# A change to a kernel

A Trainium2 kernel in raw Bass. Each change is traced through the code before it is run; then its result is given, and at the end why.

## The inputs

From the reference program:

~~~python
D_MODEL = 1024
BATCH = 1
SEQ = 256
DEPTH = 1
HEAD_DIM = 64
BRANCH_WIDTH = D_MODEL // 2
N_BRANCHES = 4
N_HEADS = BRANCH_WIDTH // HEAD_DIM
SSM_HEADS = N_HEADS
SSM_GROUPS = 2
SSM_STATE = 128
SSM_CONV = 4
SSM_CHUNK = 256
SSM_BC = SSM_GROUPS * SSM_STATE
SSM_CONV_DIM = BRANCH_WIDTH + 2 * SSM_BC
MOBA_BLOCK = 256
MOBA_TOPK = 3
MOBA_Q_CHUNK = 64
FOX_Q_BLOCK = 128
SWA_WINDOW = 128
SWA_KV_HEADS = 2
REL_BUCKETS = 32
REL_MAX_EXACT = REL_BUCKETS // 2
REL_MAX_DISTANCE = 1024
N_BIAS_HEADS = 2 * N_HEADS
D_FF = 256 * math.ceil(8 * D_MODEL / 3 / 256)
NORM_EPS = 1e-6
SPLIT_SIZES = (
    BRANCH_WIDTH,
    SSM_CONV_DIM,
    SSM_HEADS,
    3 * BRANCH_WIDTH,
    3 * BRANCH_WIDTH,
    N_HEADS,
    BRANCH_WIDTH,
    2 * SWA_KV_HEADS * HEAD_DIM,
    N_BRANCHES * D_MODEL,
)
D_IN_PROJ = sum(SPLIT_SIZES)
SPLIT_POINTS = [int(v) for v in np.cumsum(SPLIT_SIZES)[:-1]]
D_CONV = 1024
CONV_WIDTH = 31
RWKV_HEAD = 64
RWKV_HEADS = D_MODEL // RWKV_HEAD
def setup_inputs(seed=0):
    out = dict(first_inputs(seed))
    for name, value in second_inputs(seed + 1).items():
        if name != "x":
            out[name + "_2"] = value
    return out
def setup_inputs(seed=0):
    import zlib
    import numpy as np
    out = dict(_drawn_inputs(seed))
    spreads = {}
    factors = {'conv_b': 4.322,
     'sinks': 4.054,
     'ada_b_2': 8.0,
     'conv_b_2': 8.0,
     'conv_ln_g_2': 6.812,
     'conv_ln_b_2': 64.0,
     'rwkv_w2_2': 8.0,
     'rwkv_a0_2': 8.0,
     'rwkv_k_k_2': 18.558,
     'rwkv_k_a_2': 6.25,
     'rwkv_gn_g_2': 4.464,
     'rwkv_gn_b_2': 59.559}
    for name, (base, spread) in spreads.items():
        noise = np.random.default_rng([zlib.crc32(name.encode()), seed]).standard_normal(out[name].shape)
        drawn = base * np.exp(spread * noise) if base else spread * noise
        out[name] = jnp.asarray(drawn.astype(out[name].dtype))
    for name, factor in factors.items():
        out[name] = (out[name] * factor).astype(out[name].dtype)
    return out
~~~

## The kernel

This version passes the check below. Parts that the changes do not touch are left out, as marked.

~~~python
import math
from contextlib import ExitStack
import numpy as np
import concourse.bass as bass
from concourse import mybir
F32 = mybir.dt.float32
ACT = mybir.ActivationFunctionType
ALU = mybir.AluOpType
AX = mybir.AxisListType
T = 256
D = 1024
P = 128
KT = D // P
TT = T // P
W = 512
HD = 64
NH = W // HD
PAIRS = NH // 2
N_BR = 4
GROUPS = 2
D_FF = 2816
FF_TILES = D_FF // P
# ... lines 23 to 38 left out
def columns(*fields):
    at, out = 0, {}
# ... lines 41 to 44 left out
PCOL, NPCOL = columns(("norm_mix", KT), ("norm_ffn", KT), ("norm_final", KT), ("norm_g", KT),
# ... lines 46 to 49 left out
RCOL, NRCOL = columns(("dt_bias", NH), ("forget_bias", NH), ("a_log", NH), ("sinks", NH))
CCOL, NCCOL = columns(("ident", P), ("flip", P), ("upper", P), ("ones", P), ("upper2", P),
# ... lines 52 to 55 left out
NKEPT = CCOL["onehot"]
NFIRST = CCOL["off_first"]
# ... lines 58 to 97 left out
    def __init__(self, sem, by=1):
        self.sem, self.by, self.n, self.value = sem, by, 0, {}
    def step(self, name):
        self.n += self.by
        assert self.value.get(name, self.n) == self.n, name
        self.value[name] = self.n
        return self.sem, self.by
    def upto(self, name):
        return self.sem, self.value.get(name, 1)
class Dry:
# ... lines 108 to 110 left out
    scalar_tensor_tensor = tensor_reduce = tensor_tensor_reduce = reciprocal = memset = dma_start = nothing
    wait_ge = then_inc = nothing
def build(nc, a, out):
    with ExitStack() as ctx:
        def sb(name, *shape):
            return ctx.enter_context(nc.sbuf_tensor(name, list(shape), F32))
        def tally(name, by=1):
            return Tally(ctx.enter_context(nc.semaphore(name)), by)
        pe, act, dve, pool = (tally("steps_done_by_" + n) for n in ("pe", "act", "dve", "pool"))
# ... lines 120 to 128 stand in the diff
        to_out = tally("stores_to_out", 16)
        cst = sb("cst", P, NKEPT)
        par = sb("par", P, NPCOL)
        row = sb("row", P, NRCOL)
        bank = [ctx.enter_context(nc.psum_tensor(f"bank{n}", [P, 512], F32)) for n in range(8)]
        slots = sb("slots", P, N_SLOTS, D)
        slot = [slots[:, n, :] for n in range(N_SLOTS)]
        hT = sb("hT", P, KT, T)
        x = sb("x", P, TT, D)
# ... lines 138 to 144 stand in the diff
        padA = sb("padA", P, 30 + T)
        conv = sb("conv", P, T)
        th = sb("th", P, T)
        g_dram = nc.dram_tensor("g_scratch", [2 * NH, 3 * P], F32, kind="Internal")
        cum_dram = nc.dram_tensor("cum_scratch", [2 * NH, 3 * P], F32, kind="Internal")
        def C(name, n=P, rows=P, off=0):
            return cst[0:rows, CCOL[name] + off:CCOL[name] + off + n]
        def PC(name, j=0, n=1):
            return par[:, PCOL[name] + j:PCOL[name] + j + n]
        def view3(ap, n):
            return ap.rearrange("p (a b) -> p a b", b=n)
        def half(n):
            return bank[n][:, 0:T]
        ident, flip, ones = C("ident"), C("flip"), C("ones")
        cT = PC("c", 0, KT)
        pad1 = padA[:, 0:CONV1 - 1 + T]
        quarter = [(t, h) for t in range(TT) for h in range(2)]
        ARENA = 30800
        arena = sb("arena", P, ARENA)
        used = [0]
        def carve(*shape, rows=P):
            n = int(np.prod(shape))
            v = arena[0:rows, used[0]:used[0] + n]
            used[0] += n
            assert used[0] <= ARENA, used[0]
            if len(shape) == 2:
                v = v.rearrange("p (a b) -> p a b", a=shape[0])
            elif len(shape) == 3:
                v = v.rearrange("p (a b c) -> p a b c", a=shape[0], b=shape[1])
            return v
        xn = arena[:, 8 * T:8 * T + TT * D].rearrange("p (t d) -> p t d", t=TT)
# ... lines 176 to 186 left out
        cmask = carve(P)
# ... lines 188 to 192 left out
        cst1 = carve(NFIRST - NKEPT)
        cumT = carve(3 * P)
        wdv = carve(KT, P + 2 * NH)
# ... lines 196 to 205 left out
        acb = carve(2, T)
        cm = carve(2, 3 * P)
# ... lines 208 to 211 left out
        dec = [carve(3 * P) for _ in range(2)]
# ... lines 213 to 215 left out
        rsb = carve(T)
        mixT = carve(KT, T)
        tb = [carve(T) for _ in range(N_BR)]
# ... lines 219 to 229 stand in the diff
        rsc = carve(T)
        low_rank = carve(2 * KT, P)
# ... lines 232 to 238 stand in the diff
        XW = {n: carve(T) for n in "rkv"}
        kkr, kk, rn, t1, kp, aT, bT = (carve(T) for _ in range(7))
        lw, en, odd = (carve(T) for _ in range(3))
# ... lines 242 to 244 left out
        Af = [carve(T) for _ in range(2)]
        Rf = [carve(T) for _ in range(3)]
        Nt, Xs, Gs = (carve(CHUNKS, CHUNK) for _ in range(3))
# ... lines 248 to 266 left out
        S = {b: bank[2 + n] for n, b in enumerate("bcd")}
        O = {"b": bank[7][:, 0:T], "c": bank[7][:, T:], "d": bank[6][:, 0:T], "y": bank[6][:, T:]}
        TURN = {"b": bank[5], "c": bank[2], "d": bank[3]}
        NR = 9
        R_, K_, V_, VAL, GATE, OGP, ROG, GCP, GRP = range(NR)
        LAST = R_PAIRS - 1
        NEXT, OWN = (VAL, GATE, K_, R_, V_), (OGP, ROG, GCP, GRP)
# ... lines 274 to 277 left out
        def proj(w, q):
            return half(PLACE[w, q] % 2)
# ... lines 280 to 286 left out
        def cst2_of(name, n=CHUNK, off=0):
            at = CCOL[name] - NFIRST + off
# ... lines 289 to 298 left out
        def project(e, psum, w, rhs, kt=KT):
            for k in range(kt):
                end = e.matmul(psum, w[:, k * P:(k + 1) * P], rhs[:, k, :], start=k == 0, stop=k == kt - 1)
            return end
        def turn_tokens(e, b, src, k):
            for t in range(TT):
                end = e.transpose(bank[b][:, t * P:(t + 1) * P], src[:, t, k * P:(k + 1) * P], ident)
            return end
# ... lines 307 to 310 left out
        def pe_norm(e, tag):
            e.wait_ge(*dve.upto(f"{tag}.xn1"))
            for k in range(KT):
                if k >= 4:
                    e.wait_ge(*dve.upto(f"{tag}.h{k - 4}"))
                turn_tokens(e, k % 4, xn, k).then_inc(*pe.step(f"{tag}.turn{k}"))
# ... lines 317 to 469 left out
        def pe_mix(e):
            e.wait_ge(*dve.upto("ya.sq"))
            e.wait_ge(*act.upto(f"gate7.{PAIRS - 1}"))
            sum_channels(e, half(0), sqs, W // P).then_inc(*pe.step("ya.sum"))
            for m in range(KT):
                for b in (1, 2, 3, 0):
                    e.wait_ge(*in_slot[b].upto(f"wb{b}.{m}"))
                    if m == 0:
                        if b == 1:
                            e.wait_ge(*act.upto(f"yt.d.{PAIRS - 1}"))
                        if b == 0:
                            e.wait_ge(*dve.upto("ya.y3"))
# ... lines 482 to 540 stand in the diff
            return e.matmul(bank[4][:, T:2 * T], lo2[:, j, :], AL, start=True, stop=True)
        def decay_mm(e):
            for t in range(TT):
# ... lines 544 to 546 left out
        def products(e, out, lhs, rhs):
# ... lines 548 to 556 left out
        def projection(e, w, q):
            n = PLACE[w, q]
            e.wait_ge(*in_slot[w].upto(f"rw{w}.{q}"))
            if n > 1:
                before, pair = ORDER[n - 2]
                if before in (OGP, ROG):
                    e.wait_ge(*dve.upto(f"{'og' if before == OGP else 'rg'}.{pair}"))
                else:
                    name = {VAL: "hv", GATE: "cth", R_: "pad.r", K_: "pad.k", V_: "pad.v", GCP: "gc", GRP: "gr"}[before]
                    e.wait_ge(*act.upto(f"{name}.{pair}"))
            for k in range(KT):
                end = e.matmul(proj(w, q), slot[w][:, k * P:(k + 1) * P], hT[:, k, :], start=k == 0, stop=k == KT - 1)
                if k == KT - 1:
                    end.then_inc(*pe.step(f"p{w}.{q}"))
                yield
# ... lines 572 to 583 left out
        def early_output(e, m):
# ... lines 585 to 591 left out
            if m == 2:
                e.wait_ge(*dve.upto("ln.ms"))
            if m == 3:
                e.wait_ge(*act.upto(f"gc.{LAST}"))
                e.wait_ge(*act.upto(f"gr.{LAST}"))
            for k in range(KT - 2):
# ... lines 598 to 606 stand in the diff
            low_rank_mm(e, 0).then_inc(*pe.step("low.0"))
            for _ in projection(e, R_, 0):
                pass
            e.wait_ge(*in_cst2.upto("cst2"))
# ... lines 611 to 613 left out
            e.wait_ge(*dve.upto("kk.sq.0"))
            e.matmul(half(5), C("pair"), rn, start=True, stop=True).then_inc(*pe.step("kk.sum.0"))
# ... lines 616 to 905 left out
        def act_heads(e, i):
# ... lines 907 to 909 left out
            def exps(hh):
                for n, b in enumerate("bcd"):
                    for t in range(TT):
# ... lines 913 to 918 left out
                        e.activation(Lg[hh][:, n, cols], Lg[hh][:, n, cols], ACT.Exp, bias=mx[:, m:m + 1], scale=-1.0,
                                     accum_out=sm[:, m:m + 1]).then_inc(*act.step(f"e.{b}{hh}.{t}.{i}"))
            def turned(b, hh):
                e.wait_ge(*pe.upto(f"t.{b}{hh}.{i}"))
                if i:
                    e.wait_ge(*pe.upto(f"pv.y0d1.{i - 1}"))
                e.activation(PT[hh]["bcd".index(b)], TURN[b][:, 0:3 * P], ACT.Copy).then_inc(*act.step(f"pt.{b}{hh}.{i}"))
# ... lines 926 to 952 left out
            for n, (b, done) in enumerate((("b", "pv.c0b1"), ("c", "pv.c0b1"), ("d", "pv.y0d1"))):
                e.wait_ge(*pe.upto(f"{done}.{i}"))
                e.activation(YT[1 + n][:, i, :], O[b], ACT.Copy, scale=0.5).then_inc(*act.step(f"yt.{b}.{i}"))
            for j in range(4, 8):
                gate(j)
        def act_mix(e):
# ... lines 959 to 1001 stand in the diff
                e.wait_ge(*dve.upto(f"R.{j - 1}"))
            e.activation(lw, bank[4][:, 0:T], ACT.Tanh, scale=0.5).then_inc(*act.step(f"lw.tanh.{j}"))
            e.activation(aT, bank[4][:, T:2 * T], ACT.Tanh, bias=a0h[:, j:j + 1], scale=0.5).then_inc(*act.step(f"a.tanh.{j}"))
        def act_decays(e, j):
            e.wait_ge(*pe.upto(f"cw.{j}"))
            if j == 0:
                e.wait_ge(*pool.upto("ex.first"))
            e.activation(en, bank[4][:, 0:T], ACT.Exp, bias=mid[:, 0:1], scale=-1.0).then_inc(*act.step(f"en.{j}"))
# ... lines 1010 to 1029 left out
        def act_gate(e, q):
# ... lines 1031 to 1033 left out
            e.activation(cth, proj(GATE, q), ACT.Tanh, scale=0.5).then_inc(*act.step(f"cth.{q}"))
        def act_output(e, j):
            e.wait_ge(*pe.upto(f"O{CHUNKS - 1}.{j}"))
            if j:
                e.wait_ge(*dve.upto(f"YR.{j - 1}"))
            e.activation(Oc, half(6), ACT.Copy).then_inc(*act.step(f"Oc.{j}"))
# ... lines 1040 to 1046 stand in the diff
            act_decays(e, 0)
            act_kk(e, 0)
            act_pad(e, "v", V_, 0)
# ... lines 1050 to 1159 left out
        def dve_scales(e, tag, ms, eps):
            e.wait_ge(*ms)
            e.tensor_scalar(stat[:, 2:4], stat[:, 0:2], 1.0 / D, eps, ALU.mult, ALU.add).then_inc(*dve.step(f"{tag}.ms"))
            e.wait_ge(*act.upto(f"{tag}.sd"))
            e.reciprocal(stat[:, 4:6], stat[:, 2:4]).then_inc(*dve.step(f"{tag}.rs"))
            e.wait_ge(*dve.upto(f"{tag}.rs"))
        def dve_norm(e, tag, weight):
            dve_scales(e, tag, act.upto(f"{tag}.sq{TT - 1}"), 1e-6)
            for t in range(TT):
                e.tensor_scalar(xn[:, t, :], x[:, t, :], stat[:, 4 + t:5 + t], None, ALU.mult).then_inc(*dve.step(f"{tag}.xn{t}"))
            for k in range(KT):
                e.wait_ge(*pe.upto(f"{tag}.turn{k}"))
                e.tensor_scalar(hT[:, k, :], half(k % 4), PC(weight, k), None, ALU.mult).then_inc(*dve.step(f"{tag}.h{k}"))
# ... lines 1173 to 1236 left out
        def dve_heads(e, i):
# ... lines 1238 to 1247 left out
            def maxima(hh):
                for n, b in enumerate("bcd"):
# ... lines 1250 to 1255 left out
                    for t, (at, m) in enumerate(((0, P), (P, T))):
                        add = cm[:, hh, at:at + m] if b == "c" else Hk[:, r, T - m:T]
                        k = 6 * hh + 2 * n + t
                        e.tensor_tensor_reduce(out=Lg[hh][:, n, at + t:at + t + m], in0=S[b][:, at:at + m], in1=add, scale=1.0,
                                               scalar=nsink[:, 2 * i + hh:2 * i + hh + 1] if b == "d" else 3e38, op0=ALU.add, op1=ALU.min,
                                               accum_out=mx[:, k:k + 1]).then_inc(*dve.step(f"mx.{b}{hh}{t}.{i}"))
            def weights(hh):
# ... lines 1263 to 1266 left out
                for n, b in enumerate("bcd"):
                    for t in range(TT):
                        at, m = (0, P) if t == 0 else (P + 1, T)
# ... lines 1270 to 1272 left out
            def turned(hh):
                e.wait_ge(*pe.upto(f"t.c{hh}.{i}"))
                if i:
                    e.wait_ge(*pe.upto(f"pv.c0b1.{i - 1}"))
                e.tensor_copy(PT[hh][1], TURN["c"][:, 0:3 * P]).then_inc(*dve.step(f"pt.c{hh}.{i}"))
# ... lines 1278 to 1329 left out
        def dve_mix(e):
# ... lines 1331 to 1341 left out
            for k in range(W // P):
                e.scalar_tensor_tensor(out=YT[0][:, k, :], in0=YT[0][:, k, :], scalar=PC("ssm_norm", k), in1=rsb,
                                       op0=ALU.mult, op1=ALU.mult).then_inc(*dve.step(f"ya.y{k}"))
            for m in range(KT):
                for b in (1, 2, 3, 0):
                    e.wait_ge(*pe.upto(f"br{b}.{m}"))
                    if m and b == 1:
# ... lines 1349 to 1396 stand in the diff
            e.scalar_tensor_tensor(out=low, in0=low, scalar=PC("mu", 24), in1=padz[:, 1:],
                                   op0=ALU.mult, op1=ALU.add).then_inc(*dve.step("lora.s"))
            e.wait_ge(*dve.upto("lora.s"))
            e.wait_ge(*pool.upto("AL.zero"))
            e.tensor_copy(AL[HD:P, :], low[HD:P, :]).then_inc(*dve.step("AL"))
# ... lines 1402 to 1449 left out
        def taps(e, q, lo, hi):
            for n in range(lo, hi):
                w = par[:, PCOL["conv_k"] + q * CONV2 + n:PCOL["conv_k"] + q * CONV2 + n + 1]
                o, src = odd if n % 2 else CU[:, q, :], padA[:, n:n + T]
# ... lines 1454 to 1722 left out
        def pool_heads(e, i):
# ... lines 1724 to 1729 left out
            for hh in range(2):
# ... lines 1731 to 1735 left out
                e.tensor_copy(Lg[hh][:, 2, P:SROW:LOGIT], nsink[:, r:r + 1].to_broadcast([P, 2])).then_inc(*pool.step(f"sink{hh}.{i}"))
        def pool_mix(e, m):
            e.wait_ge(*dve.upto(f"br3.{m}"))
            e.tensor_tensor(tb[2], tb[2], tb[3], ALU.add).then_inc(*pool.step(f"mix23.{m}"))
            e.wait_ge(*dve.upto(f"br0.{m}"))
            e.tensor_tensor(tb[0], tb[0], tb[1], ALU.add).then_inc(*pool.step(f"mix01.{m}"))
# ... lines 1742 to 1750 stand in the diff
            e.memset(padA[:, :], 0.0).then_inc(*pool.step("pad2.zero"))
            for n in "krv":
                e.memset(pads[n], 0.0).then_inc(*pool.step(f"pad.{n}.zero"))
            e.memset(ex, math.exp(MID)).then_inc(*pool.step("ex.first"))
# ... lines 1755 to 1779 left out
        def load(e, n, src, name, rows=P, width=D):
            return e.dma_start(slot[n][0:rows, 0:width], src).then_inc(*in_slot[n].step(name))
# ... lines 1782 to 1839 left out
        def sp_mix(e):
            free = {0: f"qb.{PAIRS - 1}", 1: f"kb.{PAIRS - 1}", 2: f"vbc.{PAIRS - 1}", 3: f"vbc.{PAIRS - 1}"}
            for m in range(KT):
                for b in (1, 2, 3, 0):
                    e.wait_ge(*pe.upto(f"br{b}.{m - 1}" if m else free[b]))
                    load(e, b, a["w_br"][m * 4 + b, :, :], f"wb{b}.{m}", width=W)
# ... lines 1846 to 1881 stand in the diff
            for j in range(1, R_PAIRS):
                if j < LAST:
                    for w in NEXT:
                        load_projection(w, j + 1)
                for w in OWN:
                    load_projection(w, j)
# ... lines 1888 to 1915 left out
        def sync(e):
            sp_pre(e)
            for i in range(PAIRS):
                sp_heads(e, i)
            sp_mix(e)
            sp_ffn(e)
            sp_rwkv(e)
            sp_out(e)
# ... lines 1924 to 1930 stand in the diff
        def _(e):
            tensor(e)
        @block.scalar
        def _(e):
            scalar(e)
        @block.vector
        def _(e):
            vector(e)
        @block.gpsimd
        def _(e):
            gpsimd(e)
        @block.sync
        def _(e):
# ... lines 1944 to 1950 left out
def layouts(w):
    o = {"x": w["x"][0], "cst": shape_constants(), "rel_bias": w["rel_bias"]}
    par = np.zeros((P, NPCOL), np.float32)
# ... lines 1954 to 1972 left out
    both = lambda s: np.concatenate([wi[:, s:s + HD]] * 2, 1)
# ... lines 1974 to 1996 left out
    lo = np.concatenate([w["rwkv_w2_2"][0], w["rwkv_a2_2"][0]], 0)
# ... lines 1998 to 2012 left out
~~~

## The check

Each version is built for the chip and then run in the instruction-level simulator with its race detector on. The run must end, and the outputs must be finite and agree with the reference within bounds. A version can fail by a data race, a semaphore race, a deadlock, NaN or inf, wrong values, a read of memory that it has not written, or a refusal by the build. The simulator fills memory that was never written with NaN and refuses most reads of bytes that still belong to an earlier tile. The race detector takes semaphore waits and drains, with what follows from them, as order. Queue order serves between TensorE's matmuls and transposes, except in the row-tile case below; on another engine it does not order a compute instruction's write after an earlier compute instruction's read, whatever the distance. It also counts as data races, when nothing orders them, two engines on one PSUM bank and 32-partition quadrant, reads included; two matmuls from different row tiles of one tiling mode into one bank and quadrant; and two Pool instructions in which different Q7 cores both read or both write the same 16 partitions, the cores being counted from each operand's start partition. A wait on an engine's compute instruction covers its earlier compute instructions. Most reads of SBUF or PSUM bytes last written under another tensor's name are refused, padding included.

## Change 1, to the kernel above

~~~diff
--- before.py
+++ after.py
@@ -120,9 +120,9 @@
         N_SLOTS = 12
         in_slot = [tally(f"loads_into_slot{n}", 16) for n in range(N_SLOTS)]
         in_x = [tally(f"loads_into_x{t}", 16) for t in range(TT)]
-        in_ident, in_cst, in_par, in_row, in_relb, in_cst1, in_wdv, in_hk, in_cst2, in_lo2, in_cmask, in_acb, in_cm = (
+        in_ident, in_cst, in_par, in_row, in_relb, in_cst1, in_wdv, in_hk, in_cst2, in_lo2, in_cmask, in_acb, in_cm, in_g = (
             tally("loads_into_" + n, 16)
-            for n in ("ident", "cst", "par", "row", "relb", "cst1", "wdv", "hk", "cst2", "lo2", "cmask", "acb", "cm"))
+            for n in ("ident", "cst", "par", "row", "relb", "cst1", "wdv", "hk", "cst2", "lo2", "cmask", "acb", "cm", "g"))
         in_ada = [tally(f"loads_into_ada{n}", 16) for n in range(2)]
         to_g = tally("stores_to_g", 16)
         to_cum = tally("stores_to_cum", 16)
@@ -138,7 +138,8 @@
         x3T = x[:, :, :].rearrange("p t d -> p (t d)").rearrange("p (k n) -> p k n", n=T)
         adaA = sb("adaA", P, 3 * D)
         stat = sb("stat", P, 6)
-        small = sb("small", P, 56)
+        small = sb("small", P, 64)
+        sums = sb("sums", P, 24)
         warm = sb("warm", P, 1)
         relb = sb("relb", REL_BUCKETS, 2 * NH)
         sc = sb("sc", P, KT)
@@ -219,11 +220,26 @@
         FF_STEP = 2
         FF_TRIPS = FF_TILES // FF_STEP
         ud = [carve(T) for _ in range(FF_STEP)]
-        gu = [carve(T) for _ in range(FF_STEP)]
+        HELD = FF_TILES - 7
+        gu = [carve(T) for _ in range(FF_STEP + 5)]
         tg = [carve(T) for _ in range(FF_STEP)]
+        diag = [carve(P) for _ in range(4)]
+        gsq = arena[:, 24 * T:24 * T + D]
+        x2 = arena[:, 16 * T:16 * T + TT * D].rearrange("p (t d) -> p t d", t=TT)
         mod = small[:, 0:24]
         gs = small[:, 24:32]
         a0h, oka, kah = small[:, 32:40], small[:, 40:48], small[:, 48:56]
+        gsg = small[:, 56:64]
+        def tokens(t):
+            return slice(t * P, (t + 1) * P)
+        def columns_half(h):
+            return slice(h * 512, (h + 1) * 512)
+        def turned(b, k):
+            return bank[b + k // 4][:, k % 4 * P:(k % 4 + 1) * P]
+        def gu_tile(n):
+            return gu[n % 2 if n < 17 else n - 15]
+        def down_slot(n):
+            return (2, 5)[n % 2] if n < 17 else n - 11
         used[0] = 0
         YR, CU, OG, GC, GR = (carve(KT, T) for _ in range(5))
         TW, AL = carve(T), carve(T)
@@ -232,7 +248,6 @@
         lo2, lo2w = low_rank[:, 0:KT, :], low_rank[:, KT:, :]
         cst2 = carve(CCOL["cmask"] - NFIRST)
         padz = carve(1 + T)
-        xg = OG[:, :, :].rearrange("p k n -> p (k n)").rearrange("p (t d) -> p t d", t=TT)
         low = carve(T)
         block2_end = used[0]
         pads = {n: carve(1 + T) for n in ("r", "k", "v")}
@@ -482,59 +497,112 @@
                     else:
                         e.wait_ge(*dve.upto(f"br{b}.{m - 1}"))
                     project(e, half(b), slot[b][:, 0:W], YT[b], kt=W // P).then_inc(*pe.step(f"br{b}.{m}"))
-        def rows_times(e, w, lhs, start, stop):
-            for n, (t, h) in enumerate(quarter):
-                end = e.matmul(bank[4 + n][:, :], lhs[:, t * P:(t + 1) * P], w[:, h * 512:(h + 1) * 512],
-                               start=start, stop=stop)
+        def rows_times(e, t, w, lhs, start, stop):
+            for h in range(2):
+                end = e.matmul(bank[4 + 2 * t + h][:, :], lhs[:, tokens(t)], w[:, columns_half(h)], start=start, stop=stop)
+            return end
+        def turn_scaled(e, b, src, t, by):
+            for k in range(KT):
+                end = e.matmul(turned(b, k), src[:, t, k * P:(k + 1) * P], by, start=True, stop=True)
             return end
         def pe_w_out(e):
             for k in range(KT):
                 e.wait_ge(*in_slot[4 + k].upto(f"wo{k}"))
                 e.wait_ge(*pool.upto(f"mix.{k}"))
-                rows_times(e, slot[4 + k], mixT[:, k, :], k == 0, k == KT - 1).then_inc(*pe.step(f"out{k}"))
+                end = rows_times(e, 0, slot[4 + k], mixT[:, k, :], k == 0, k == KT - 1)
+            end.then_inc(*pe.step("out.first"))
+            for k in range(KT):
+                if k == 4:
+                    e.wait_ge(*dve.upto("norm2.diag0"))
+                    turn_scaled(e, 0, x, 0, diag[0]).then_inc(*pe.step("norm2.turn0"))
+                rows_times(e, 1, slot[4 + k], mixT[:, k, :], k == 0, k == KT - 1).then_inc(*pe.step(f"out{k}"))
+        def modulation(e, n):
+            if n == 0:
+                e.wait_ge(*dve.upto(f"ada5.{PAIRS - 1}"))
+            e.matmul(bank[2 * (n % 2)][:, T:2 * T], ones, adaA[:, n * T:(n + 1) * T], start=True, stop=True).then_inc(*pe.step(f"mod.mm{n}"))
+        def half_project(e, psum, w, t):
+            for k in range(KT):
+                end = e.matmul(psum[:, tokens(t)], w[:, k * P:(k + 1) * P], hT[:, k, tokens(t)], start=k == 0, stop=k == KT - 1)
+            return end
+        def pe_ffn_first(e):
+            e.wait_ge(*act.upto("norm2.h3.0"))
+            e.wait_ge(*dve.upto("norm2.h7.0"))
+            for f in range(FF_STEP):
+                for n, what in enumerate("gu"):
+                    e.wait_ge(*in_slot[3 * f + n].upto(f"w{what}{f}.0"))
+                    half_project(e, half(2 * f + n), slot[3 * f + n], 0)
+            e.wait_ge(*dve.upto("norm2.diag1"))
+            turn_scaled(e, 4, x, 1, diag[1]).then_inc(*pe.step("norm2.turn1"))
+            modulation(e, 0)
+            modulation(e, 1)
+            e.wait_ge(*act.upto("norm2.h3.1"))
+            e.wait_ge(*dve.upto("norm2.h7.1"))
+            for f in range(FF_STEP):
+                for n, what in enumerate("gu"):
+                    half_project(e, half(2 * f + n), slot[3 * f + n], 1).then_inc(*pe.step(f"{what}{f}.0"))
         def pe_ffn(e):
-            e.wait_ge(*dve.upto(f"ada5.{PAIRS - 1}"))
-            for j in range(24):
-                end = e.matmul(bank[3][:, T + j:T + j + 1], adaA[:, j * P:(j + 1) * P], ones[:, 0:1], start=True, stop=True)
-            end.then_inc(*pe.step("mod.mm"))
-            pe_norm(e, "norm2")
-            e.wait_ge(*dve.upto("x1.3"))
+            def down(t, n):
+                return rows_times(e, t, slot[down_slot(n)], gu_tile(n), n == 0, n == FF_TILES - 1)
+            pe_ffn_first(e)
             for i in range(FF_TRIPS):
+                if i:
+                    for f in range(FF_STEP):
+                        e.wait_ge(*dve.upto(f"tg2.{f}.{i - 1}"))
+                        n = 2 * i + f
+                        if n <= 12:
+                            e.wait_ge(*dve.upto(f"mod.x{n - 2}"))
+                        if n < 12:
+                            modulation(e, n)
+                        e.wait_ge(*in_slot[3 * f].upto(f"wg{f}.{i}"))
+                        project(e, half(2 * f), slot[3 * f], hT).then_inc(*pe.step(f"g{f}.{i}"))
+                        e.wait_ge(*in_slot[3 * f + 1].upto(f"wu{f}.{i}"))
+                        e.wait_ge(*act.upto(f"ud{f}.{i - 1}"))
+                        project(e, half(2 * f + 1), slot[3 * f + 1], hT).then_inc(*pe.step(f"u{f}.{i}"))
                 for f in range(FF_STEP):
-                    for n, what in enumerate("gu"):
-                        e.wait_ge(*in_slot[3 * f + n].upto(f"w{what}{f}.{i}"))
-                        if i == 0:
-                            e.wait_ge(*dve.upto("mod"))
-                        elif what == "g":
-                            e.wait_ge(*dve.upto(f"tg2.{f}.{i - 1}"))
-                        else:
-                            e.wait_ge(*act.upto(f"ud{f}.{i - 1}"))
-                        project(e, half(2 * f + n), slot[3 * f + n], hT).then_inc(*pe.step(f"{what}{f}.{i}"))
-                for f in range(FF_STEP):
-                    e.wait_ge(*in_slot[3 * f + 2].upto(f"wd{f}.{i}"))
+                    n = 2 * i + f
+                    e.wait_ge(*in_slot[down_slot(n)].upto(f"wd{n}"))
                     e.wait_ge(*dve.upto(f"gu{f}.{i}"))
-                    rows_times(e, slot[3 * f + 2], gu[f], i == 0 and f == 0, i == FF_TRIPS - 1 and f == FF_STEP - 1).then_inc(*pe.step(f"down{f}.{i}"))
+                    end = down(0, n)
+                    if n < HELD:
+                        down(1, n).then_inc(*pe.step(f"down{n}"))
+                    if n == FF_TILES - 2:
+                        down(1, HELD).then_inc(*pe.step(f"down{HELD}"))
+            end.then_inc(*pe.step("down.first"))
         def pe_norm34(e):
-            e.wait_ge(*in_slot[N_SLOTS - 2].upto("g_row"))
-            for h in range(2):
-                end = e.matmul(bank[h][:, :], ones[0:1, :], slot[N_SLOTS - 2][0:1, h * 512:(h + 1) * 512], start=True, stop=True)
-            end.then_inc(*pe.step("g_final"))
-            e.wait_ge(*dve.upto("norm3.x3"))
-            for k in range(KT):
-                if k >= 4:
-                    e.wait_ge(*act.upto(f"norm3.h{k - 4}"))
-                turn_tokens(e, 2 + k % 4, xg, k).then_inc(*pe.step(f"norm3.turn{k}"))
-            e.wait_ge(*dve.upto("norm4.x1"))
-            for k in range(KT):
-                if k >= 4:
-                    e.wait_ge(*dve.upto(f"norm4.s{k - 4}"))
-                turn_tokens(e, (6, 7, 0, 1)[k % 4], xn, k).then_inc(*pe.step(f"norm4.turn{k}"))
+            def down(n):
+                return rows_times(e, 1, slot[down_slot(n)], gu_tile(n), False, n == FF_TILES - 1).then_inc(*pe.step(f"down{n}"))
+            def low_rank_half(t):
+                for k in range(KT):
+                    if t and k < 4:
+                        e.wait_ge(*act.upto(f"norm4.s{k}.{t}"))
+                    elif t:
+                        e.wait_ge(*dve.upto(f"norm4.s{k}.{t}"))
+                    end = e.matmul(half(5)[:, tokens(t)], slot[N_SLOTS - 1][:, k * P:(k + 1) * P], hT[:, k, tokens(t)],
+                                   start=k == 0, stop=k == KT - 1)
+                return end
+            for n in range(HELD + 1, FF_TILES - 1):
+                down(n)
+            e.wait_ge(*dve.upto("norm4.diag0"))
+            turn_scaled(e, 4, x2, 0, diag[1]).then_inc(*pe.step("norm4.turn0"))
+            e.wait_ge(*dve.upto("norm3.diag0"))
+            turn_scaled(e, 2, x2, 0, diag[0]).then_inc(*pe.step("norm3.turn0"))
+            down(FF_TILES - 1)
             e.wait_ge(*in_slot[N_SLOTS - 1].upto("wlora"))
-            e.wait_ge(*act.upto("norm3.h7"))
-            for k in range(KT):
-                e.wait_ge(*dve.upto(f"norm4.s{k}"))
-                end = e.matmul(half(5), slot[N_SLOTS - 1][:, k * P:(k + 1) * P], hT[:, k, :], start=k == 0, stop=k == KT - 1)
-            end.then_inc(*pe.step("lora"))
+            e.wait_ge(*act.upto("norm4.s3.0"))
+            e.wait_ge(*dve.upto("norm4.s7.0"))
+            low_rank_half(0)
+            e.wait_ge(*in_slot[VAL].upto("rw%d.0" % VAL))
+            half_project(e, proj(VAL, 0), slot[VAL], 0)
+            e.wait_ge(*in_slot[GATE].upto("rw%d.0" % GATE))
+            half_project(e, proj(GATE, 0), slot[GATE], 0)
+            e.wait_ge(*dve.upto("norm4.diag1"))
+            turn_scaled(e, 6, x2, 1, diag[3]).then_inc(*pe.step("norm4.turn1"))
+            low_rank_half(1).then_inc(*pe.step("lora"))
+            half_project(e, proj(VAL, 0), slot[VAL], 1).then_inc(*pe.step(f"p{VAL}.0"))
+            e.wait_ge(*act.upto("norm3.h7.0"))
+            e.wait_ge(*dve.upto("norm3.diag1"))
+            turn_scaled(e, 2, x2, 1, diag[2]).then_inc(*pe.step("norm3.turn1"))
+            half_project(e, proj(GATE, 0), slot[GATE], 1).then_inc(*pe.step(f"p{GATE}.0"))
         def low_rank_mm(e, j):
             for t in range(TT):
                 e.matmul(bank[4][:, t * P:(t + 1) * P], TW[:, t * P:(t + 1) * P], lo2w[:, j, :], start=True, stop=True)
@@ -598,9 +666,8 @@
                 e.matmul(half(b), slot[s][:, k * P:(k + 1) * P], YR[:, k, :], start=k == 0, stop=False)
                 yield
         def pe_first(e):
-            for w in (VAL, GATE, K_):
-                for _ in projection(e, w, 0):
-                    pass
+            for _ in projection(e, K_, 0):
+                pass
             e.wait_ge(*in_lo2.upto("w0"))
             e.wait_ge(*act.upto("TW"))
             e.wait_ge(*dve.upto("AL"))
@@ -959,43 +1026,66 @@
             sqrt_table(e, "ya")
             e.wait_ge(*dve.upto("ya.ms"))
             e.activation(rsb, rsb, ACT.Sqrt).then_inc(*act.step("ya.sd"))
+        def act_squares(e, tag, t, src, rows, at):
+            for h in range(2):
+                n = 2 * t + h
+                e.wait_ge(*dve.upto(f"{rows}.{n}"))
+                e.activation(xn[:, t, columns_half(h)], src[:, t, columns_half(h)], ACT.Square,
+                             accum_out=sums[:, at + n:at + n + 1]).then_inc(*act.step(f"{tag}.sq{n}"))
         def act_norm2(e):
             e.wait_ge(*act.upto("ya.table"))
             sqrt_table(e, "norm2")
             for t in range(TT):
-                e.wait_ge(*dve.upto(f"x1.{2 * t + 1}"))
-                e.activation(xn[:, t, :], x[:, t, :], ACT.Square, accum_out=stat[:, t:t + 1]).then_inc(*act.step(f"norm2.sq{t}"))
-            e.wait_ge(*dve.upto("norm2.ms"))
-            e.activation(stat[:, 2:4], stat[:, 2:4], ACT.Sqrt).then_inc(*act.step("norm2.sd"))
+                act_squares(e, "norm2", t, x, "x1", 0)
+                e.wait_ge(*dve.upto(f"norm2.ms{t}"))
+                e.activation(sums[:, 4 + t:5 + t], sums[:, 4 + t:5 + t], ACT.Sqrt, scale=1.0 / D).then_inc(*act.step(f"norm2.sd{t}"))
+                e.wait_ge(*pe.upto(f"norm2.turn{t}"))
+                for k in range(4):
+                    e.activation(hT[:, k, tokens(t)], turned(4 * t, k), ACT.Copy, scale=PC("norm_ffn", k)).then_inc(*act.step(f"norm2.h{k}.{t}"))
         def act_ffn(e):
             for i in range(FF_TRIPS):
                 for f in range(FF_STEP):
+                    n = 2 * i + f
                     e.wait_ge(*pe.upto(f"g{f}.{i}"))
                     if i:
                         e.wait_ge(*dve.upto(f"gu{f}.{i - 1}"))
                     e.activation(tg[f], half(2 * f), ACT.Tanh, scale=0.5).then_inc(*act.step(f"tg{f}.{i}"))
                     e.wait_ge(*pe.upto(f"u{f}.{i}"))
                     e.activation(ud[f], half(2 * f + 1), ACT.Copy, scale=0.5).then_inc(*act.step(f"ud{f}.{i}"))
+                if i == 6:
+                    e.wait_ge(*in_g.upto("g"))
+                    e.activation(gsq, gsq, ACT.Square).then_inc(*act.step("g.sq"))
         def act_norm34(e):
+            def deviations(t):
+                e.wait_ge(*dve.upto(f"norm3.ms{t}"))
+                e.activation(sums[:, 20 + t:21 + t], sums[:, 16 + t:17 + t], ACT.Sqrt, scale=1.0 / D).then_inc(*act.step(f"norm3.sd{t}"))
+                e.wait_ge(*dve.upto(f"norm4.ms{t}"))
+                e.activation(sums[:, 22 + t:23 + t], sums[:, 22 + t:23 + t], ACT.Sqrt).then_inc(*act.step(f"norm4.sd{t}"))
+            def scaled(t):
+                e.wait_ge(*pe.upto(f"norm4.turn{t}"))
+                for k in range(4):
+                    e.activation(hT[:, k, tokens(t)], turned(4 + 2 * t, k), ACT.Identity, bias=mod[:, k:k + 1],
+                                 scale=gsg[:, k:k + 1]).then_inc(*act.step(f"norm4.s{k}.{t}"))
             sqrt_table(e, "norm3")
-            for t in range(TT):
-                e.wait_ge(*dve.upto(f"x2.{2 * t + 1}"))
-                e.activation(xn[:, t, :], x[:, t, :], ACT.Square, accum_out=stat[:, t:t + 1]).then_inc(*act.step(f"norm3.sq{t}"))
-            e.wait_ge(*dve.upto("norm3.ms"))
-            e.activation(stat[:, 2:4], stat[:, 2:4], ACT.Sqrt).then_inc(*act.step("norm3.sd"))
-            for t in range(TT):
-                e.wait_ge(*dve.upto(f"norm3.x{2 * t + 1}"))
-                e.activation(xn[:, t, :], xg[:, t, :], ACT.Square, accum_out=stat[:, t:t + 1]).then_inc(*act.step(f"norm4.sq{t}"))
-            e.wait_ge(*dve.upto("norm4.ms"))
-            e.activation(stat[:, 2:4], stat[:, 2:4], ACT.Sqrt).then_inc(*act.step("norm4.sd"))
-            for k in range(KT):
-                e.wait_ge(*pe.upto(f"norm3.turn{k}"))
-                e.activation(x3T[:, k, :], half(2 + k % 4), ACT.Copy).then_inc(*act.step(f"norm3.h{k}"))
+            act_squares(e, "norm3", 0, x2, "x2", 8)
+            deviations(0)
+            e.wait_ge(*dve.upto("gsg"))
+            scaled(0)
+            act_squares(e, "norm3", 1, x2, "x2", 8)
+            e.wait_ge(*pe.upto("norm3.turn0"))
+            act_residual(e, 0, 0, 3)
+            deviations(1)
+            act_residual(e, 0, 3, 5)
+            scaled(1)
+            act_residual(e, 0, 5, 8)
             e.wait_ge(*pe.upto("lora"))
             e.wait_ge(*pool.upto("padz.zero"))
             e.activation(padz[:, 1:], half(5), ACT.Copy).then_inc(*act.step("lora.pad"))
             e.wait_ge(*dve.upto("lora.s"))
             e.activation(TW[0:HD, :], low[0:HD, :], ACT.Tanh).then_inc(*act.step("TW"))
+        def act_residual(e, t, lo, hi):
+            for k in range(lo, hi):
+                e.activation(x3T[:, k, tokens(t)], turned(2, k), ACT.Copy, scale=PC("norm_final", k)).then_inc(*act.step(f"norm3.h{k}.{t}"))
         def act_low_rank(e, j):
             e.wait_ge(*pe.upto(f"low.{j}"))
             if j:
@@ -1040,7 +1130,10 @@
             e.activation(osq, half(6), ACT.Square, scale=HD ** -0.5).then_inc(*act.step(f"osq.{j}"))
         def act_first(e):
             act_value(e, 0)
+            e.wait_ge(*pe.upto("norm3.turn1"))
+            act_residual(e, 1, 0, 4)
             act_gate(e, 0)
+            act_residual(e, 1, 4, 8)
             act_pad(e, "k", K_, 0)
             act_low_rank(e, 0)
             act_pad(e, "r", R_, 0)
@@ -1349,48 +1442,91 @@
                         e.wait_ge(*pool.upto(f"mix.{m - 1}"))
                     e.scalar_tensor_tensor(out=tb[b], in0=gates[:, m + b * KT, :], scalar=1.0, in1=half(b),
                                            op0=ALU.add, op1=ALU.mult).then_inc(*dve.step(f"br{b}.{m}"))
+        def dve_norm2(e, t):
+            e.wait_ge(*pe.upto("out7" if t else "out.first"))
+            for h in range(2):
+                n, half_row = 2 * t + h, x[:, t, columns_half(h)]
+                e.tensor_tensor(half_row, bank[4 + n][:, :], half_row, ALU.add).then_inc(*dve.step(f"x1.{n}"))
+            e.wait_ge(*act.upto(f"norm2.sq{2 * t + 1}"))
+            e.tensor_scalar(sums[:, 4 + t:5 + t], sums[:, 2 * t:2 * t + 1], sums[:, 2 * t + 1:2 * t + 2], 1e-6 * D,
+                            ALU.add, ALU.add).then_inc(*dve.step(f"norm2.ms{t}"))
+            e.wait_ge(*act.upto(f"norm2.sd{t}"))
+            e.reciprocal(sums[:, 6 + t:7 + t], sums[:, 4 + t:5 + t]).then_inc(*dve.step(f"norm2.rs{t}"))
+            e.wait_ge(*dve.upto(f"norm2.rs{t}"))
+            e.tensor_scalar(diag[t], ident, sums[:, 6 + t:7 + t], None, ALU.mult).then_inc(*dve.step(f"norm2.diag{t}"))
+            e.wait_ge(*pe.upto(f"norm2.turn{t}"))
+            for k in range(4, KT):
+                e.tensor_scalar(hT[:, k, tokens(t)], turned(4 * t, k), PC("norm_ffn", k), None, ALU.mult).then_inc(*dve.step(f"norm2.h{k}.{t}"))
+        def dve_modulation(e, n):
+            e.wait_ge(*pe.upto(f"mod.mm{n}"))
+            for j in range(2):
+                end = e.tensor_tensor_reduce(out=tb[0][:, j * P:(j + 1) * P], in0=bank[2 * (n % 2)][:, T + j * P:T + (j + 1) * P], in1=ident,
+                                             scale=1.0, scalar=0.0, op0=ALU.mult, op1=ALU.add, accum_out=mod[:, 2 * n + j:2 * n + j + 1])
+            end.then_inc(*dve.step(f"mod.x{n}"))
         def dve_ffn(e):
-            e.wait_ge(*pe.upto("out7"))
-            for n, (t, h) in enumerate(quarter):
-                half_row = x[:, t, h * 512:(h + 1) * 512]
-                e.tensor_tensor(half_row, bank[4 + n][:, :], half_row, ALU.add).then_inc(*dve.step(f"x1.{n}"))
-            dve_norm(e, "norm2", "norm_ffn")
-            e.wait_ge(*pe.upto("mod.mm"))
-            e.tensor_tensor(mod, bank[3][:, T:T + 24], PC("ada_b", 0, 24), ALU.add).then_inc(*dve.step("mod"))
-            e.wait_ge(*dve.upto("mod"))
-            e.scalar_tensor_tensor(out=gs, in0=mod[:, KT:2 * KT], scalar=1.0, in1=PC("norm_g", 0, KT),
-                                   op0=ALU.add, op1=ALU.mult).then_inc(*dve.step("gs"))
+            for t in range(TT):
+                dve_norm2(e, t)
             e.tensor_scalar(a0h, PC("a0", 0, KT), 0.5, None, ALU.mult).then_inc(*dve.step("a0h"))
             e.tensor_scalar(oka, PC("k_a", 0, KT), -0.5, 1.0, ALU.mult, ALU.add).then_inc(*dve.step("oka"))
             e.tensor_scalar(kah, PC("k_a", 0, KT), 0.5, None, ALU.mult).then_inc(*dve.step("kah"))
             for i in range(FF_TRIPS):
                 for f in range(FF_STEP):
+                    n = 2 * i + f
                     e.wait_ge(*act.upto(f"tg{f}.{i}"))
                     e.scalar_tensor_tensor(out=tg[f], in0=tg[f], scalar=1.0, in1=half(2 * f),
                                            op0=ALU.add, op1=ALU.mult).then_inc(*dve.step(f"tg2.{f}.{i}"))
                     e.wait_ge(*dve.upto(f"tg2.{f}.{i}"))
                     e.wait_ge(*act.upto(f"ud{f}.{i}"))
-                    if i:
-                        e.wait_ge(*pe.upto(f"down{f}.{i - 1}"))
-                    e.tensor_tensor(gu[f], tg[f], ud[f], ALU.mult).then_inc(*dve.step(f"gu{f}.{i}"))
+                    if 1 < n < 17:
+                        e.wait_ge(*pe.upto(f"down{n - 2}"))
+                    e.tensor_tensor(gu_tile(n), tg[f], ud[f], ALU.mult).then_inc(*dve.step(f"gu{f}.{i}"))
+                    if n < 12:
+                        dve_modulation(e, n)
+                    if n == 12:
+                        e.wait_ge(*dve.upto("mod.x11"))
+                        e.tensor_tensor(mod, mod, PC("ada_b", 0, 24), ALU.add).then_inc(*dve.step("mod"))
+                        e.wait_ge(*dve.upto("mod"))
+                        e.scalar_tensor_tensor(out=gs, in0=mod[:, KT:2 * KT], scalar=1.0, in1=PC("norm_g", 0, KT),
+                                               op0=ALU.add, op1=ALU.mult).then_inc(*dve.step("gs"))
+                        e.wait_ge(*dve.upto("gs"))
+                        e.tensor_tensor(gsg, gs, PC("norm_final", 0, KT), ALU.mult).then_inc(*dve.step("gsg"))
         def dve_norm34(e):
-            e.wait_ge(*pe.upto(f"down1.{FF_TRIPS - 1}"))
-            for n, (t, h) in enumerate(quarter):
-                half_row = x[:, t, h * 512:(h + 1) * 512]
-                e.tensor_tensor(half_row, bank[4 + n][:, :], half_row, ALU.add).then_inc(*dve.step(f"x2.{n}"))
-            dve_scales(e, "norm3", act.upto("norm3.sq1"), 1e-6)
-            e.wait_ge(*pe.upto("g_final"))
-            for n, (t, h) in enumerate(quarter):
-                c = slice(h * 512, (h + 1) * 512)
-                e.scalar_tensor_tensor(out=xg[:, t, c], in0=x[:, t, c], scalar=stat[:, 4 + t:5 + t], in1=bank[h][:, :],
-                                       op0=ALU.mult, op1=ALU.mult).then_inc(*dve.step(f"norm3.x{n}"))
-            dve_scales(e, "norm4", act.upto("norm4.sq1"), 1e-6)
             for t in range(TT):
-                e.tensor_scalar(xn[:, t, :], xg[:, t, :], stat[:, 4 + t:5 + t], None, ALU.mult).then_inc(*dve.step(f"norm4.x{t}"))
-            for k in range(KT):
-                e.wait_ge(*pe.upto(f"norm4.turn{k}"))
-                e.tensor_scalar(hT[:, k, :], half((6, 7, 0, 1)[k % 4]), gs[:, k:k + 1], mod[:, k:k + 1],
-                                ALU.mult, ALU.add).then_inc(*dve.step(f"norm4.s{k}"))
+                e.wait_ge(*pe.upto(f"down{FF_TILES - 1}" if t else "down.first"))
+                for h in range(2):
+                    n, c = 2 * t + h, columns_half(h)
+                    e.tensor_tensor(x2[:, t, c], bank[4 + n][:, :], x[:, t, c], ALU.add).then_inc(*dve.step(f"x2.{n}"))
+                e.wait_ge(*act.upto("g.sq"))
+                for h in range(2):
+                    n, c = 2 * t + h, columns_half(h)
+                    e.wait_ge(*act.upto(f"norm3.sq{n}"))
+                    if h:
+                        e.tensor_scalar(sums[:, 16 + t:17 + t], sums[:, 8 + n - 1:8 + n], sums[:, 8 + n:9 + n], 1e-6 * D,
+                                        ALU.add, ALU.add).then_inc(*dve.step(f"norm3.ms{t}"))
+                        e.wait_ge(*dve.upto(f"norm4.sum{n - 1}"))
+                    e.tensor_tensor_reduce(out=xn[:, t, c], in0=xn[:, t, c], in1=gsq[:, c], scale=1.0,
+                                           scalar=sums[:, 12 + n - 1:12 + n] if h else 0.0, op0=ALU.mult, op1=ALU.add,
+                                           accum_out=sums[:, 12 + n:13 + n]).then_inc(*dve.step(f"norm4.sum{n}"))
+                n = 2 * t + 1
+                e.wait_ge(*dve.upto(f"norm3.ms{t}"))
+                e.reciprocal(sums[:, 18 + t:19 + t], sums[:, 16 + t:17 + t]).then_inc(*dve.step(f"norm3.r{t}"))
+                e.wait_ge(*dve.upto(f"norm4.sum{n}"))
+                e.wait_ge(*dve.upto(f"norm3.r{t}"))
+                e.tensor_scalar(sums[:, 22 + t:23 + t], sums[:, 12 + n:13 + n], sums[:, 18 + t:19 + t], 1e-6,
+                                ALU.mult, ALU.add).then_inc(*dve.step(f"norm4.ms{t}"))
+                e.wait_ge(*act.upto(f"norm3.sd{t}"))
+                e.reciprocal(sums[:, 20 + t:21 + t], sums[:, 20 + t:21 + t]).then_inc(*dve.step(f"norm3.rs{t}"))
+                e.wait_ge(*act.upto(f"norm4.sd{t}"))
+                e.reciprocal(sums[:, 22 + t:23 + t], sums[:, 22 + t:23 + t]).then_inc(*dve.step(f"norm4.rs{t}"))
+                e.wait_ge(*dve.upto(f"norm3.rs{t}"))
+                e.wait_ge(*dve.upto(f"norm4.rs{t}"))
+                e.tensor_scalar(diag[1 + 2 * t], ident, sums[:, 20 + t:21 + t], sums[:, 22 + t:23 + t],
+                                ALU.mult, ALU.mult).then_inc(*dve.step(f"norm4.diag{t}"))
+                e.tensor_scalar(diag[2 * t], ident, sums[:, 20 + t:21 + t], None, ALU.mult).then_inc(*dve.step(f"norm3.diag{t}"))
+                e.wait_ge(*pe.upto(f"norm4.turn{t}"))
+                for k in range(4, KT):
+                    e.tensor_scalar(hT[:, k, tokens(t)], turned(4 + 2 * t, k), gsg[:, k:k + 1], mod[:, k:k + 1],
+                                    ALU.mult, ALU.add).then_inc(*dve.step(f"norm4.s{k}.{t}"))
             e.wait_ge(*act.upto("lora.pad"))
             e.tensor_tensor(low, padz[:, 0:T], padz[:, 1:], ALU.subtract).then_inc(*dve.step("lora.d"))
             e.wait_ge(*dve.upto("lora.d"))
@@ -1742,9 +1878,8 @@
             e.wait_ge(*pool.upto(f"mix01.{m}"))
             e.tensor_tensor(mixT[:, m, :], tb[0], tb[2], ALU.add).then_inc(*pool.step(f"mix.{m}"))
         def pool_norm34(e):
-            e.wait_ge(*dve.upto("x2.3"))
+            e.wait_ge(*pe.upto("out7"))
             e.memset(low_rank[:, KT:, :], 0.0).then_inc(*pool.step("lo2w.zero"))
-            e.wait_ge(*act.upto("norm3.h7"))
             e.memset(TW, 1.0).then_inc(*pool.step("TW.one"))
             e.memset(AL, 0.0).then_inc(*pool.step("AL.zero"))
             e.memset(padz, 0.0).then_inc(*pool.step("padz.zero"))
@@ -1846,36 +1981,34 @@
             for k, step in enumerate(("qc", "kc", "qd", "xs", "zs", "gate6", "gate7", "gate5")):
                 e.wait_ge(*pe.upto(f"{step}.{PAIRS - 1}"))
                 load(e, 4 + k, a["w_out"][k * P:(k + 1) * P, :], f"wo{k}")
-            e.wait_ge(*pe.upto("out6"))
-            e.dma_start(slot[N_SLOTS - 2][0:1, :], a["g_final"]).then_inc(*in_slot[N_SLOTS - 2].step("g_row"))
-            e.wait_ge(*pe.upto("out7"))
+        def sp_block2_constants(e):
+            e.dma_start(gsq, a["g_final"].to_broadcast([P, D])).then_inc(*in_g.step("g"))
             load(e, N_SLOTS - 1, a["w_lora"], "wlora")
+            e.dma_start(cst2, a["cst"][:, NFIRST:CCOL["cmask"]]).then_inc(*in_cst2.step("cst2"))
+            e.dma_start(lo2, a["lora2"].rearrange("k p n -> p k n")).then_inc(*in_lo2.step("lo2"))
+            e.wait_ge(*pool.upto("lo2w.zero"))
+            e.dma_start(lo2w[0:HD, :, :], a["lora2"][:, 0:HD, :].rearrange("k p n -> p k n")).then_inc(*in_lo2.step("w2"))
+            e.dma_start(lo2w[HD:HD + 1, :, :], a["w0"].rearrange("o (k n) -> o k n", n=P)).then_inc(*in_lo2.step("w0"))
         def sp_ffn(e):
             free = (f"br0.{KT - 1}", f"br1.{KT - 1}", f"br2.{KT - 1}", f"br3.{KT - 1}", "out0", "out1")
             for i in range(FF_TRIPS):
+                if i == 3:
+                    sp_block2_constants(e)
                 for f in range(FF_STEP):
                     for n, what in enumerate("gu"):
                         e.wait_ge(*pe.upto(f"{what}{f}.{i - 1}" if i else free[3 * f + n]))
                         load(e, 3 * f + n, a["w_gu"][2 * (i * FF_STEP + f) + n, :, :], f"w{what}{f}.{i}")
-                    e.wait_ge(*pe.upto(f"down{f}.{i - 1}" if i else free[3 * f + 2]))
-                    row0 = (i * FF_STEP + f) * P
-                    load(e, 3 * f + 2, a["w_down"][row0:row0 + P, :], f"wd{f}.{i}")
+                    n = FF_STEP * i + f
+                    e.wait_ge(*pe.upto(free[3 * f + 2] if n < 2 else f"down{n - 2}" if n < 17 else f"out{down_slot(n) - 4}"))
+                    load(e, down_slot(n), a["w_down"][n * P:(n + 1) * P, :], f"wd{n}")
         def sp_rwkv(e):
-            e.wait_ge(*dve.upto("x2.3"))
-            e.dma_start(cst2, a["cst"][:, NFIRST:CCOL["cmask"]]).then_inc(*in_cst2.step("cst2"))
-            e.dma_start(lo2, a["lora2"].rearrange("k p n -> p k n")).then_inc(*in_lo2.step("lo2"))
             end = FF_TRIPS - 1
-            free = {VAL: f"g1.{end}", GATE: f"u1.{end}", K_: f"u0.{end}", R_: f"g0.{end}", V_: f"down0.{end}",
-                    OGP: f"down1.{end}", ROG: "out2", GCP: "out3", GRP: "out4"}
+            free = {VAL: f"g1.{end}", GATE: f"u1.{end}", K_: f"u0.{end}", R_: f"g0.{end}", V_: "down16",
+                    OGP: "down15", ROG: "down17", GCP: "down18", GRP: "down19"}
             def load_projection(w, j):
                 e.wait_ge(*pe.upto(f"p{w}.{j - 1}" if j else free[w]))
                 load(e, w, a["w_rwkv"][j * NR + w, :, :], f"rw{w}.{j}")
-            for w in (VAL, GATE):
-                load_projection(w, 0)
-            e.wait_ge(*pool.upto("lo2w.zero"))
-            e.dma_start(lo2w[0:HD, :, :], a["lora2"][:, 0:HD, :].rearrange("k p n -> p k n")).then_inc(*in_lo2.step("w2"))
-            e.dma_start(lo2w[HD:HD + 1, :, :], a["w0"].rearrange("o (k n) -> o k n", n=P)).then_inc(*in_lo2.step("w0"))
-            for w in (K_, R_, V_) + OWN:
+            for w in (VAL, GATE, K_, R_, V_) + OWN:
                 load_projection(w, 0)
             for w in NEXT:
                 load_projection(w, 1)
@@ -1924,7 +2057,7 @@
         for program in (tensor, scalar, vector, gpsimd, sync):
             program(Dry())
         for t in (pe, act, dve, pool, *in_slot, *in_x, in_ident, in_cst, in_par, in_row, in_relb, in_cst1, in_wdv, in_hk, in_cst2,
-                  in_lo2, in_cmask, in_acb, in_cm, *in_ada, to_g, to_cum, to_out):
+                  in_lo2, in_cmask, in_acb, in_cm, in_g, *in_ada, to_g, to_cum, to_out):
             t.n = 0
         block = ctx.enter_context(nc.Block())
         @block.tensor
~~~

### Trace

1. Hunks in order.
- Semaphore `in_g`; `small` widened to 64, new `sums` [P, 24].
- Carves: `gu` grows to 7 tiles, `diag` adds 4; aliases `gsq` (24T), `x2` (16T), `gsg`; helpers `tokens`, `turned`, `gu_tile`, `down_slot`; `xg` removed.
- PE: `rows_times` split by token half; `modulation` on banks 0 and 2, columns T:2T; new `pe_ffn_first`, `pe_ffn`, `pe_norm34`; of VAL, GATE and K_, `pe_first` keeps only K_.
- ACT: split norms, `g.sq`, `act_residual`.
- DVE: `dve_norm2`, `dve_modulation`, new norms 3 and 4.
- Pool: memsets after `out7`. SP: constants at trip 3, `wd{n}` loads in `down_slot(n)`, `sp_rwkv` reordered. `in_g` joins the reset list.

2. Output projection and norm 2. `out.first` closes banks 4 and 5. DVE adds x1.0 and x1.1, and ACT squares each half after `x1.{n}`. The sum takes `1e-6 * D` and the Sqrt takes `scale=1.0 / D`, so the value is sqrt(mean+eps). `turn_scaled` computes src.T @ diag, the scaled transpose, into banks 0 and 1. Were those banks still read? The last readers are the DVE `br` steps, which precede `norm2.diag0` on DVE, and PE waits for that. ACT reads bank 0 (k<4) and DVE bank 1 (k>=4), so these two never share a bank.

3. `pe_ffn_first`. Writing half(0..3) for tokens 0 waits on `norm2.h3.0` and `norm2.h7.0`, the last readers of banks 0 and 1. `norm2.turn1` fills banks 4 and 5 after `norm2.diag1`, which is later on DVE than x1.0 and x1.1. Does `modulation(0)` with `start=True` harm the token-0 group in bank 0? That group has already stopped. PSUM flags clear written bits but not data, and the token-1 matmuls open with their own start. The values survive.

4. Modulation values. Ones times `adaA[:, n*T:(n+1)*T]` puts each column sum on all partitions. Multiplying by `ident` and summing picks column j*P+p for partition p, into `mod[:, 2n+j]`. For n = 0..11 that fills 24 columns. The successive writes of `tb[0]` are separated by `e.wait_ge(*dve.upto(f"tg2.{f}.{i}"))`, which is later than the previous mod.x. The values are sound.

5. Bank sharing of modulation. `modulation(n)` writes bank 2*(n%2), which is bank 2f since n=2i+f. The `g{f}.i` product occupies half(2f) of the same bank. DVE reads the modulation columns after `gu{f}.i`, as `mod.x{n}`. Hence PE may not write bank 2f for trip i+1 before `mod.x{n}` has finished. Disjoint columns do not help, because one bank and quadrant may not be used by two engines at once, as the Trainium skill's PSUM page states.
- n=2 (i=1, f=0): PE waits `tg2.0.0` and `mod.x0`, then writes bank 0.
- n=3: PE waits `tg2.1.0` and `mod.x1`, then writes bank 2.
- n=11 (i=5, f=1): PE waits `mod.x9`, runs modulation 11 into bank 2, then g1.5.
- n=12 (i=6, f=0): `n <= 12`, so PE waits `mod.x10`, then writes g0.6 into bank 0.
- n=13 (i=6, f=1): `if n <= 12` is false. PE waits only `tg2.1.5`, then in_slot, then writes g1.6 into bank 2.

6. Is `mod.x11` covered another way? DVE order at i=5, f=1 is `tg2.1.5`, `gu1.5`, then `dve_modulation(e, 11)` with its two reads of bank 2, cols T:2T. PE's latest DVE waits before g1.6 are `gu1.5` (for down 11), `tg2.0.5`, `mod.x10` and `tg2.1.5`. All of them lie before `mod.x11`. The wait at n=12 adds nothing, since `gu1.5` already follows `mod.x10`; the needed wait would be on the odd step.

7. Indirect paths to g1.6. The ACT wait before u0.6 is `ud0.5`, which depends on PE only. The loads wg0.6, wu0.6 and wg1.6 follow SP waits on g0.5, u0.5, g1.5, and `down10` for wd12. SP's only Pool wait is `lo2w.zero`, itself after `out7`. DVE's `wait mod.x11` sits in its n=12 branch and is not seen by PE until `tg2.0.6` at trip 7. Nothing orders the DVE reads of bank 2 before the g1.6 matmuls. This is a PSUM bank conflict between PE write and DVE read. The down matmuls and g0.6, u0.6 give time on the clock, but time is not order.

8. Remaining FFN. `gu_tile` maps n=15 to gu[1], 16 to gu[0], 17..21 to gu[2..6]. DVE waits `down14` before n=16, and the fresh tiles need no wait. The token-1 downs run 0..14 in the loop, 15 at n=20, then 16..20 and 21 in norm 3/4: each once, start at 0, stop at 21. Slots for n=17..21 are 6..10, freed by out2..out6; slot 11 holds `wlora`. No cycle appears here.

9. Norms 3 and 4. x2 is squared into xn; `norm4.sum` weights it by `gsq`, squared by ACT after `in_g`. S+eps*D gives 1/S in column 18, so `sum*r+1e-6` is the mean of the normalized square. diag[1] holds both factors and `gsg` carries norm_final and gs, so the algebra agrees. `x3T` overwrites x only after `act_squares` for t=1 waited `x2.3`. `norm3.turn1` reuses banks 2 and 3 after `norm3.h7.0`. `low_rank_half(0)` enters bank 5 after `norm4.s7.0`.

10. Early constants. cst2, lo2, TW, AL and padz are now written during the FFN. Whether those arena ranges meet `ud`, `gu`, `tg` or `diag` depends on carves left out. The arena total cannot be formed either.

11. Weighing. The missing order at n=13 is present on every schedule, since no wait reaches `mod.x11`. It concerns bank 2 in all four quadrants: DVE reading T:2T, PE writing 0:T. The numbers would stay right if the accesses happen apart, so a race report is expected before any wrong value. The unseen arena layout is a secondary risk.

Verdict before the run: it fails with a data race (chance of passing: 12 in 100).

### Result

The version failed with a data race.

~~~text
PsumBankConflict: PSUM bank conflict (core 0): PE WRITE(bank2) and the earlier DVE READ(bank2) both use PSUM bank 2, partitions 0-31, and nothing orders them: the earlier instruction is DVE instruction #472 and engine PE is only synchronized with DVE instructions through #469.
Prior Instruction I-7239 : DVE TENSOR_TENSOR_REDUCE out=[dt.float32@arena_set+21584:[[30800, 128], [1, 128]], dt.float32@small_set+23:[[64, 128], [1, 1]]] in=[dt.float32@bank2_set+384:[[512, 128], [1, 128]], dt.float32@cst_set:[[771, 128], [1, 128]], 0, 1] isa_opcode=174 verify=True op_name=TENSOR_TENSOR_REDUCE rd1_en=True subdim=0 shape=CustomDveShape.TTSS imm2=0.0 row=2 perf_max=0 stateful=False 
Current Instruction I-1783 :  PE Matmult wait:S[loads_into_slot3]>=320 out=[dt.float32@bank2_set:[[512, 128], [1, 256]]] in=[dt.float32@hT_set:[[2048, 128], [1, 256]], dt.float32@slots_set+3072:[[12288, 128], [1, 128]]] start_tensor_calc=True stop_tensor_calc=False tile_size=(128, 128) tile_position=(0, 0) 
~~~

## Trying a fix

Steps 5 to 7 found it. The DVE read into `small` column 23 is `mod.x11`, its second half, j = 1; the PE Matmult waiting on `loads_into_slot3` is `g1.6`, n = 13. `if n <= 12:` stops one step short of the last read.

~~~diff
--- before.py
+++ after.py
@@ -550,5 +550,5 @@
                         e.wait_ge(*dve.upto(f"tg2.{f}.{i - 1}"))
                         n = 2 * i + f
-                        if n <= 12:
+                        if n <= 13:
                             e.wait_ge(*dve.upto(f"mod.x{n - 2}"))
                         if n < 12:
~~~

At n = 13 PE now waits for `mod.x11` before `g1.6`; n = 12 already covers bank 0 with `mod.x10`. DVE reaches `mod.x11` after `gu1.5` and modulation 11, neither of which needs `g1.6`, so no cycle arises. No later step reads modulation columns. The remaining risk is a second fault behind this one: the early Pool memsets and constant loads rest on arena carves that are partly left out. Chance of passing: 84 in 100.

The patched version passed the check.

The run confirms that ordering `g1.6` after `mod.x11` clears the report, and no other fault shows behind it; the patched version was not run on a chip. The patch cures the fault: it adds one wait, on the odd step that lacked it. It gives up only the unordered overlap of `g1.6` with that read. No other bank 2 reuse needs mending, since the guard already covers the earlier odd steps and no modulation follows n = 11.

## Why change 1 failed

Two engines may not use one PSUM bank and quadrant without order between them, even in disjoint columns. The message applies this rule, and the Trainium skill's PSUM page states it for the chip, where two such accesses at the same time raise an error and mostly give a wrong read.

Before the change, one DVE instruction read all the modulation sums, and the trip 0 products waited for `dve.upto("mod")`.

A chip is exposed if DVE lags. No version was run on a chip; down 11, `g0.6` and `u0.6` stand between the last covering wait and `g1.6`, which makes overlap unlikely but does not exclude it.

The trace in hindsight. Steps 5 and 6 decided it: the guard stops at n = 12 while modulation 11 in bank 2 needs it at n = 13.

Step 7, false: `ud0.5`, "which depends on PE only". ACT earlier waited for `gu0.4` before `tg0.5`; that still precedes `mod.x11`.

Step 7, false: DVE's wait is "not seen by PE until `tg2.0.6` at trip 7". The `gu1.6` wait for down 13 in trip 6 already covers it, and `gu0.6` for down 12 covers `mod.x11` itself. Both come after `g1.6`, so the finding stands.

Step 10 left the arena open because carves are left out. The patched version differs from the failing one only in the guard, so its pass settles that doubt and the later steps for the check.

To carry over. When a small result shares a PSUM bank with a pipelined product, check that every reuse of the bank by another engine is ordered after the reads before it, by its own wait or by one that covers them, including the trips just after the small results end, on each parity of the loop.
